# A change to a kernel

A Trainium2 kernel in Tile for eight cores. Each change is traced through the code before it is run; then its result is given, and at the end why.

## The reference

~~~python
import jax, jax.numpy as jnp
from jax import lax
import numpy as np
D_MODEL = 1024
BATCH = 1
SEQ = 512
DEPTH = 2
N_MIXERS = 2
N_A = (DEPTH + 1) // 2
N_B = DEPTH // 2
D_FF = 2816
LRU_WIDTH = D_MODEL
LRU_HEADS = 16
LRU_HEAD_DIM = LRU_WIDTH // LRU_HEADS
LRU_C = 8.0
CONV_WIDTH = 4
SG_WIDTH = D_MODEL
SG_HEADS = 8
SG_HEAD_DIM = SG_WIDTH // SG_HEADS
CHUNK = 128
NORM_EPS = 1e-6
kernel_name = "hybrid_rglru_chunked_gmlp_macaron"
def rms_norm(x, g):
    xf = x.astype(jnp.float32)
    y = xf * lax.rsqrt(jnp.mean(xf * xf, axis=-1, keepdims=True) + NORM_EPS)
    return (y * g.astype(jnp.float32)).astype(x.dtype)
def swiglu(x, w_in, w_out):
    g, u = jnp.split(x @ w_in, 2, axis=-1)
    return (jax.nn.silu(g) * u) @ w_out
def causal_depthwise_conv(x, w, b):
    k_width = w.shape[0]
    s = x.shape[1]
    xp = jnp.pad(x, ((0, 0), (k_width - 1, 0), (0, 0)))
    out = b + xp[:, 0:s] * w[0]
    for k in range(1, k_width):
        out = out + xp[:, k:k + s] * w[k]
    return out
def block_diag_linear(x, w, b):
    bsz, s, _ = x.shape
    h, dh, _ = w.shape
    xh = x.reshape(bsz, s, h, dh)
    return (jnp.einsum('bshi,hij->bshj', xh, w) + b).reshape(bsz, s, h * dh)
def rg_lru(x, w_a, b_a, w_x, b_x, lam):
    f32 = jnp.float32
    xf = x.astype(f32)
    gate_a = jax.nn.sigmoid(block_diag_linear(xf, w_a.astype(f32), b_a.astype(f32)))
    gate_x = jax.nn.sigmoid(block_diag_linear(xf, w_x.astype(f32), b_x.astype(f32)))
    log_a = -LRU_C * gate_a * jax.nn.softplus(-lam.astype(f32))
    a = jnp.exp(log_a)
    mult = jnp.sqrt(-jnp.expm1(2.0 * log_a))
    bx = xf * gate_x * mult
    def combine(left, right):
        a_l, b_l = left
        a_r, b_r = right
        return a_l * a_r, a_r * b_l + b_r
    _, h = lax.associative_scan(combine, (a, bx), axis=1)
    return h.astype(x.dtype)
def recurrent_mixer(x, w_in, conv_w, conv_b, gate_a_w, gate_a_b, gate_x_w, gate_x_b, lam, w_out):
    y, r = jnp.split(x @ w_in, 2, axis=-1)
    y = jax.nn.gelu(y)
    r = causal_depthwise_conv(r, conv_w, conv_b)
    h = rg_lru(r, gate_a_w, gate_a_b, gate_x_w, gate_x_b, lam)
    return (y * h) @ w_out
def spatial_gating_mixer(x, w_in, v_norm, w_s, b_s, w_out):
    bsz, s, _ = x.shape
    u, v = jnp.split(jax.nn.gelu(x @ w_in), 2, axis=-1)
    v = rms_norm(v, v_norm)
    h, p, _ = w_s.shape
    c = v.shape[-1] // h
    vc = v.reshape(bsz, s // p, p, h, c)
    causal = jnp.tril(jnp.ones((p, p), dtype=bool))
    ws = jnp.where(causal[None], w_s, jnp.zeros_like(w_s))
    sg = jnp.einsum('hpq,bnqhc->bnphc', ws, vc) + b_s.T[:, :, None]
    sg = sg.reshape(bsz, s, h * c)
    return (u * sg) @ w_out
def setup_float32(seed: int = 0) -> dict:
    key = jax.random.key(0)
    ks = jax.random.split(key, 32)
    f32 = jnp.float32
    def nrm(k, shape, fan_in):
        return jax.random.normal(k, shape, f32) * (fan_in ** -0.5)
    def gain(k, shape):
        return 1.0 + 0.05 * jax.random.normal(k, shape, f32)
    def small(k, shape):
        return 0.01 * jax.random.normal(k, shape, f32)
    x = jax.random.normal(ks[0], (BATCH, SEQ, D_MODEL), f32)
    a0 = jax.random.uniform(ks[14], (N_A, LRU_WIDTH), f32, 0.9, 0.999)
    p0 = a0 ** (1.0 / LRU_C)
    rec_lambda = jnp.log(p0) - jnp.log1p(-p0)
    return {
        "x": x,
        "ffn1_norm": gain(ks[1], (DEPTH, D_MODEL)),
        "ffn1_w_in": nrm(ks[2], (DEPTH, D_MODEL, 2 * D_FF), D_MODEL),
        "ffn1_w_out": nrm(ks[3], (DEPTH, D_FF, D_MODEL), D_FF),
        "mix_norm": gain(ks[4], (DEPTH, D_MODEL)),
        "ffn2_norm": gain(ks[5], (DEPTH, D_MODEL)),
        "ffn2_w_in": nrm(ks[6], (DEPTH, D_MODEL, 2 * D_FF), D_MODEL),
        "ffn2_w_out": nrm(ks[7], (DEPTH, D_FF, D_MODEL), D_FF),
        "rec_w_in": nrm(ks[8], (N_A, D_MODEL, 2 * LRU_WIDTH), D_MODEL),
        "rec_conv_w": nrm(ks[9], (N_A, CONV_WIDTH, LRU_WIDTH), CONV_WIDTH),
        "rec_conv_b": small(ks[10], (N_A, LRU_WIDTH)),
        "rec_gate_a_w": nrm(ks[11], (N_A, LRU_HEADS, LRU_HEAD_DIM, LRU_HEAD_DIM), LRU_HEAD_DIM),
        "rec_gate_a_b": small(ks[12], (N_A, LRU_HEADS, LRU_HEAD_DIM)),
        "rec_gate_x_w": nrm(ks[13], (N_A, LRU_HEADS, LRU_HEAD_DIM, LRU_HEAD_DIM), LRU_HEAD_DIM),
        "rec_gate_x_b": small(ks[15], (N_A, LRU_HEADS, LRU_HEAD_DIM)),
        "rec_lambda": rec_lambda,
        "rec_w_out": nrm(ks[16], (N_A, LRU_WIDTH, D_MODEL), LRU_WIDTH),
        "sg_w_in": nrm(ks[17], (N_B, D_MODEL, 2 * SG_WIDTH), D_MODEL),
        "sg_v_norm": gain(ks[18], (N_B, SG_WIDTH)),
        "sg_w_s": nrm(ks[19], (N_B, SG_HEADS, CHUNK, CHUNK), CHUNK),
        "sg_b_s": 1.0 + 0.1 * jax.random.normal(ks[20], (N_B, SG_HEADS, CHUNK), f32),
        "sg_w_out": nrm(ks[21], (N_B, SG_WIDTH, D_MODEL), SG_WIDTH),
        "final_norm": gain(ks[22], (D_MODEL,)),
    }
def reference_float32(x, ffn1_norm, ffn1_w_in, ffn1_w_out, mix_norm, ffn2_norm, ffn2_w_in, ffn2_w_out,
              rec_w_in, rec_conv_w, rec_conv_b, rec_gate_a_w, rec_gate_a_b, rec_gate_x_w, rec_gate_x_b,
              rec_lambda, rec_w_out, sg_w_in, sg_v_norm, sg_w_s, sg_b_s, sg_w_out, final_norm):
    h = x
    for i in range(DEPTH):
        h = h + 0.5 * swiglu(rms_norm(h, ffn1_norm[i]), ffn1_w_in[i], ffn1_w_out[i])
        hn = rms_norm(h, mix_norm[i])
        j = i // N_MIXERS
        if i % N_MIXERS == 0:
            m = recurrent_mixer(hn, rec_w_in[j], rec_conv_w[j], rec_conv_b[j], rec_gate_a_w[j], rec_gate_a_b[j],
                                rec_gate_x_w[j], rec_gate_x_b[j], rec_lambda[j], rec_w_out[j])
        else:
            m = spatial_gating_mixer(hn, sg_w_in[j], sg_v_norm[j], sg_w_s[j], sg_b_s[j], sg_w_out[j])
        h = h + m
        h = h + 0.5 * swiglu(rms_norm(h, ffn2_norm[i]), ffn2_w_in[i], ffn2_w_out[i])
    return rms_norm(h, final_norm)
_drawn_inputs = setup_float32
def setup_float32(seed=0):
    import zlib
    import numpy as np
    out = dict(_drawn_inputs(seed))
    spreads = {}
    factors = {'rec_gate_a_b': 48.25, 'rec_gate_x_b': 32.603, 'sg_v_norm': 3.62}
    for name, (base, spread) in spreads.items():
        noise = np.random.default_rng([zlib.crc32(name.encode()), seed]).standard_normal(out[name].shape)
        drawn = base * np.exp(spread * noise) if base else spread * noise
        out[name] = __import__('jax').numpy.asarray(drawn.astype(out[name].dtype))
    for name, factor in factors.items():
        out[name] = (out[name] * factor).astype(out[name].dtype)
    return out
def setup_inputs():
    return {k: jnp.asarray(v).astype(jnp.bfloat16) for k, v in setup_float32(0).items()}
def reference(**inputs):
    out = reference_float32(**{k: v.astype(jnp.float32) for k, v in inputs.items()})
    return jax.tree.map(lambda v: v.astype(jnp.bfloat16), out)
~~~

## The kernel

This version passes the check below. Parts that the changes do not touch are left out, as marked.

~~~python
import heapq
from concourse import mybir
import concourse.bass as bass
from concourse.masks import make_identity
BF = mybir.dt.bfloat16
F32 = mybir.dt.float32
I32 = mybir.dt.int32
ALU = mybir.AluOpType
ACTF = mybir.ActivationFunctionType
AX = mybir.AxisListType
NCH = 4
T = 128
D = 1024
KT = 8
FF = 352
EPS = 1e-6
NS = 6
MAGIC = 1597063007.0
NA, NB, NK = 0.9411765, 0.4705882, 1.00173
NQ = (NK * NB) ** 0.5
RA, RB, RC = -3.1477206393832047, 4.454175598622117, 0.4335691566076589
GROUP = [list(range(8))]
ALL = ("core_a", "core_b", "hbm")
def input_shard_spec():
    return {
        "ffn1_w_out": (None, ALL, None),
        "ffn2_w_out": (None, ALL, None),
        "rec_conv_w": (None, None, ALL),
        "rec_conv_b": (None, ALL),
        "rec_gate_a_w": (None, ALL, None, None),
        "rec_gate_a_b": (None, ALL, None),
        "rec_gate_x_w": (None, ALL, None, None),
        "rec_gate_x_b": (None, ALL, None),
        "rec_lambda": (None, ALL),
        "rec_w_out": (None, ALL, None),
        "sg_v_norm": (None, ALL),
        "sg_w_s": (None, ALL, None, None),
        "sg_b_s": (None, ALL, None),
        "sg_w_out": (None, ALL, None),
    }
class Buf:
    def __init__(self, pool, tag, shape, dt, bufs):
        self.pool, self.tag, self.shape, self.dt, self.bufs = pool, tag, shape, dt, bufs
        self.t = None
    def __getitem__(self, k):
        return self.t[k]
class Corners:
    def __init__(self, bank):
        self.bank, self.free = bank, [0, 1, 2]
    def tile(self, shape, dt, **_):
        i = self.free.pop(0)
        ap = self.bank[0:shape[0], i]
        return Corner((ap if dt == F32 else ap.bitcast(dt))[:, 0:shape[1]], i)
    def give(self, t):
        self.free.append(t.i)
class Corner:
    def __init__(self, ap, i):
        self.ap, self.i = ap, i
    def __getitem__(self, k):
        return self.ap[k]
class Op:
    __slots__ = ("eng", "dur", "fn", "deps", "lat", "c", "bonus", "bufs", "end", "n", "succ", "ready", "idx", "tail", "prio", "late")
class Plan:
    AFTER = {"PE": 0.2, "ACT": 0.145, "DVE": 0.13, "POOL": 0.1, "SP": 0.0}
    ENGINES = ("PE", "ACT", "DVE", "POOL", "SP")
    TICK = 3.413
    def __init__(self, fill):
        self.ops = []
        self.fill = fill
    def op(self, eng, dur, fn, deps=(), bufs=(), lat=0.0, c=0, bonus=0.0):
        o = Op()
        o.eng, o.dur, o.fn, o.lat = eng, dur, fn, lat
        o.deps = [d for d in deps if d is not None]
        o.bufs = list(bufs)
        o.c, o.bonus = c, bonus
        o.succ = []
        o.idx = len(self.ops)
        o.late = lat > 1 and dur < 0.2 and eng == "POOL"
        for d in o.deps:
            d.succ.append(o)
        self.ops.append(o)
        return o
    def _delay(self, a, b):
        if a.eng == "PE" == b.eng:
            return 0.0
        return self.AFTER[a.eng] + a.lat
    def play(self, step, noise, emit):
# ... lines 88 to 106 left out
        while done < len(ops):
# ... lines 108 to 116 left out
            for e in self.ENGINES:
# ... lines 118 to 150 left out
                for b in o.bufs:
                    if id(b) not in taken:
                        taken.add(id(b))
                        slots[b.tag] = slots.get(b.tag, 0) + 1
                        if emit:
                            b.t = b.pool.tile(b.shape, b.dt, name=b.tag, tag=b.tag, bufs=b.bufs)
# ... lines 157 to 177 left out
    def run(self):
        tries = [(step, noise) for step in (4.0, 5.0, 6.0) for noise in range(8)]
        best = min(tries, key=lambda t: self.play(*t, False))
        return self.play(*best, True)
def kernel(tc, ins, outs):
    nc = tc.nc
    out = outs[0]
    pid = nc.sync.partition_id()
    pid_act = nc.scalar.partition_id()
    with (
        tc.sbuf_pool(name="wt", bufs=1) as wp,
        tc.sbuf_pool(name="wk", bufs=1) as wk,
        tc.psum_pool(name="ps", bufs=1) as pp,
        tc.manual_schedule(),
    ):
        build(tc, nc, ins, out, pid, pid_act, wp, wk, pp)
def build(tc, nc, ins, out, pid, pid_act, wp, wk, pp):
    act_, dve, pe, pool, sp = nc.scalar, nc.vector, nc.tensor, nc.gpsimd, nc.sync
    x0 = wp.tile([128, D], BF, name="x0")
    hn0 = wp.tile([128, KT, T], BF, name="hn0")
    n1 = wp.tile([16, 128], BF, name="n1")
    prA = wp.tile([24, 128], BF, name="prA")
    prB = wp.tile([24, 128], BF, name="prB")
    xown = wp.tile([64, D], BF, name="xown")
    warm = wp.tile([128, 512], BF, name="warm")
    dummy = wp.tile([128, 1], F32, name="dummy")
    dve.memset(warm[:], 0.0)
    dve.memset(dummy[:], 0.0)
    for hh in range(2):
        sp.dma_start(out=x0[:, hh * 512:(hh + 1) * 512], in_=ins["x"][0, 0:T, hh * 512:(hh + 1) * 512])
    act_.activation(dummy[:], dummy[:], ACTF.Silu)
    act_.dma_start(out=n1[:], in_=ins["ffn1_norm"].rearrange("l (k p) -> (l k) p", p=128))
    xr = ins["x"][0].rearrange("(c s) d -> c s d", c=NCH)
    act_.dma_start(out=xown[:], in_=xr[:, bass.ds(pid_act * 16, 16), :])
    win, wout, mwin, mwout = {}, {}, {}, {}
    for key in ("f10", "f20", "f11", "f21"):
        win[key] = wp.tile([128, KT, 2, 384], BF, name=f"wi_{key}")
        wout[key] = wp.tile([128, 3, D], BF, name=f"wo_{key}")
    for key in ("rec", "sg"):
        mwin[key] = wp.tile([128, KT, 2, 128], BF, name=f"mwi_{key}")
        mwout[key] = wp.tile([128, D], BF, name=f"mwo_{key}")
    ident = wp.tile([128, 128], BF, name="ident")
    make_identity(nc, ident[:])
    for key in ("f10", "f20", "f11", "f21"):
        dve.memset(win[key][:, :, :, FF:384], 0.0)
    paced = []
    def load(out, in_, pace=True):
        d = sp.dma_start(out=out, in_=in_)
        if pace:
            if len(paced) >= 2:
                tc.add_manual_dep(d.ins, paced[-2].ins.name, mybir.DependencyInfo(
                    mybir.DependencyClass.Sync, mybir.DependencyReason.DATA), reason="pace")
            paced.append(d)
    def load_in(key, wi, l, gu, hh, pace=True):
        src = wi[l].rearrange("(k p) f -> p k f", p=128)
        load(win[key][:, hh * 4:(hh + 1) * 4, gu, 0:FF],
             src[:, hh * 4:(hh + 1) * 4, bass.ds(pid * FF + gu * 2816, FF)], pace)
    def load_out(key, wo, l, pace=True):
        load(wout[key][:, 0:2, :], wo[l, 0:256, :].rearrange("(k p) d -> p k d", p=128), pace)
        load(wout[key][0:96, 2, :], wo[l, 256:352, :], pace)
    def load_mix(key, wi, wo):
        src = wi[0].rearrange("(k p) f -> p k f", p=128)
        for gu in range(2):
            load(mwin[key][:, :, gu, :], src[:, :, bass.ds(pid * 128 + gu * 1024, 128)])
        load(mwout[key][:], wo[0])
    def load_ffn(key, wi, wo, l, pace=True):
        for gu in range(2):
            for hh in range(2):
                load_in(key, wi, l, gu, hh, pace)
        load_out(key, wo, l, pace)
    w1i, w1o, w2i, w2o = ins["ffn1_w_in"], ins["ffn1_w_out"], ins["ffn2_w_in"], ins["ffn2_w_out"]
    load_ffn("f10", w1i, w1o, 0, False)
    load_mix("rec", ins["rec_w_in"], ins["rec_w_out"])
    load(prB[0:16, :], ins["ffn2_norm"].rearrange("l (k p) -> (l k) p", p=128))
    load(prB[16:24, :], ins["final_norm"].rearrange("(k p) -> k p", p=128))
    load_ffn("f20", w2i, w2o, 0)
    load_ffn("f11", w1i, w1o, 1)
    load_mix("sg", ins["sg_w_in"], ins["sg_w_out"])
    wsraw = wp.tile([128, 128], BF, name="wsraw")
    bs = wp.tile([1, 128], BF, name="bs")
    gv = wp.tile([128, 128], BF, name="gv")
    load(wsraw[:], ins["sg_w_s"][0, 0])
    load(bs[:], ins["sg_b_s"][0])
    load(gv[:], ins["sg_v_norm"][0:1, :].broadcast_to([128, 128]))
    load_ffn("f21", w2i, w2o, 1)
    ones = wp.tile([128, 128], BF, name="ones")
    dve.memset(ones[:], 1.0 / D)
    epst = wp.tile([128, 16], BF, name="epst")
    dve.memset(epst[:], 0.0)
    hi = 1.02519989013671875e-3
    dve.memset(epst[0:1, :], hi)
    dve.memset(epst[32:33, :], EPS * D - hi)
    gw = wp.tile([128, 256], BF, name="gw")
    dve.memset(gw[:], 0.0)
    one1 = wp.tile([1, 128], BF, name="one1")
    dve.memset(one1[:], 1.0)
    rbuf = wp.tile([128, 3 + NCH * T], BF, name="rbuf")
    dve.memset(rbuf[:, 0:3], 0.0)
    hscan = [wp.tile([128, T], F32, name=f"hs{c}") for c in range(NCH)]
    hown = [wp.tile([128, KT, 16], F32, name=f"h{c}") for c in range(NCH)]
    n1t = wp.tile([128, 16], F32, name="n1t")
    pta = wp.tile([128, 24], F32, name="pta")
    ptb = wp.tile([128, 24], F32, name="ptb")
    sp2 = wp.tile([128, 1], F32, name="sp2")
    sp2b = wp.tile([128, 1], F32, name="sp2b")
    sqb = wp.tile([128, 1], F32, name="sqb")
    dve.memset(sqb[:], -0.5 * NQ)
    rsd = [[wp.tile([128, 8, 16], F32, name=f"rsd{i}_{c}") for c in range(NCH)] for i in range(2)]
    hb = wp.tile([128, 2], F32, name="hb")
    gvh = wp.tile([128, 128], F32, name="gvh")
    wsm = wp.tile([128, 128], BF, name="wsm")
    wsT = wp.tile([128, 128], BF, name="wsT")
    cdiag = wp.tile([128, 4, 128], BF, name="cdiag")
    adst = [[wp.tile([128, 8, 128], BF, name=f"ad{s}_{c}") for c in range(NCH)] for s in range(2)]
    gdst = [[wp.tile([128, 8, 128], BF, name=f"gd{s}_{c}") for c in range(NCH)] for s in range(2)]
    odst = [gdst[(NS - 1) % 2][c][:].rearrange("p r f -> p (r f)") for c in range(NCH)]
    sdst = [wp.tile([128, 9], F32, name=f"sd_{c}") for c in range(NCH)]
    for c in range(NCH):
        dve.memset(sdst[c][:, 8:9], EPS)
    def ad(s, c):
        return adst[s % 2][c]
    def gd(s, c):
        return gdst[s % 2][c]
    shared = [t[:] for ts in adst + gdst + rsd for t in ts] + [t[:, 0:8] for t in sdst]
    with tc.collective(replica_groups=GROUP, shared_outs=shared, sems=2 * NS * NCH + 4 * NCH) as cc:
        sems = list(cc.sems)
        NROW = {"ffn1_norm": (n1t, 0), "ffn2_norm": (ptb, 0), "final_norm": (ptb, 16)}
        rows = (
            ("lam", ins["rec_lambda"][:, :]),
            ("conv_w", ins["rec_conv_w"][0]),
            ("conv_b", ins["rec_conv_b"][:, :]),
            ("ba", ins["rec_gate_a_b"].rearrange("o h d -> o (h d)")),
            ("bx", ins["rec_gate_x_b"].rearrange("o h d -> o (h d)")),
            ("mix_norm", ins["mix_norm"].rearrange("l (k p) -> (l k) p", p=128)),
        )
        row = 0
        gwr = wp.tile([128, 2, 64], BF, name="gwr")
        prA_loads = []
        bank = pp.tile([128, 4, 128], F32, name="bank")
        junk_ps = bank[:, 3]
        corners = Corners(bank)
        def fill():
            for _ in range(4):
                pe.matmul(junk_ps, warm[:, 0:128], warm[:, 0:128], start=True, stop=True)
        P = Plan(fill)
        def B(tag, shape, dt=F32, bufs=2):
            return Buf(wk, tag, shape, dt, bufs)
        def PB(tag, shape, dt=F32, bufs=2):
            return Buf(pp, tag, shape, dt, bufs)
        def col(nm, i=0):
            t, r = NROW[nm]
            return t[:, r + i:r + i + 1]
        def cols8(nm, l=0):
            t, r = NROW[nm]
            return t[:, r + 8 * l:r + 8 * l + 8]
        def send(src_ap, dst_ap, **kw):
            sem = sems.pop()
            inc = cc.remote_dma_broadcast_einops(dst_ap, src_ap, remote_sem=sem, **kw)
            cc.wait_inc(sem, inc, acquire=[dst_ap])
        def rsqrt(v, dep, p, n, c, bonus, vbufs):
            cost = 0.065 + n / 960.0
            y = B("rsy0" + str(n), [p, n], I32, 3)
            o = P.op("DVE", cost, lambda: dve.tensor_scalar(y[:], v().bitcast(I32), -0.5, MAGIC, ALU.mult, ALU.add),
                     [dep], [y] + vbufs, c=c, bonus=bonus)
# ... lines 342 to 344 left out
            o = P.op("DVE", cost, lambda: dve.tensor_tensor(t[:], yap(), yap(), ALU.mult), [o], [t, y], **kw)
            o = P.op("DVE", cost, lambda: dve.tensor_tensor(z[:], t[:], v(), ALU.mult), [o], [t, z] + vbufs, **kw)
            o = P.op("DVE", cost, lambda: dve.scalar_tensor_tensor(w[:], z[:], RA, z[:], ALU.add, ALU.mult), [o], [z, w], **kw)
            o = P.op("DVE", cost, lambda: dve.scalar_tensor_tensor(r[:], w[:], RB, yap(), ALU.add, ALU.mult), [o], [w, r, y], **kw)
# ... lines 349 to 362 left out
        ops_n1 = P.op("DVE", 0.1, lambda: dve.tensor_scalar(n1t[:], np1[:], RC, None, ALU.mult), [o], [np1], bonus=900)
        def load_op(t):
            return P.op("SP", 0.0, lambda: None, [], lat=t, bonus=1000)
# ... lines 366 to 368 left out
        bn = 50
# ... lines 370 to 372 left out
        o = P.op("DVE", 0.07, lambda: dve.scalar_tensor_tensor(v[:], ss[:, 0:1], EPS, ss[:, 1:2], ALU.add, ALU.add), osq, [ss, v], bonus=bn)
        rs, o = rsqrt(lambda: v[:], o, 128, 1, 0, bn, [v])
        o = P.op("DVE", 0.2, lambda: dve.tensor_scalar(dg[:], ident[:], rs[:], None, ALU.mult), [o], [dg, rs], bonus=bn)
        hn_ready = []
        for half in range(2):
            xp = PB("y", [128, 4, 128], F32, 3)
            def mm(xp=xp, half=half):
                for k in range(4):
                    kk = half * 4 + k
                    pe.matmul(xp[:, k, :], x0[:, kk * 128:(kk + 1) * 128], dg[:], start=True, stop=True)
            om = P.op("PE", 0.3, mm, [o], [xp, dg], bonus=bn)
            if half == 0:
                oe = P.op("DVE", 0.6, lambda xp=xp: dve.tensor_tensor(
                    hn0[:, 0:4, :], xp[:], n1t[:, 0:4].unsqueeze(2).broadcast_to([128, 4, 128]), ALU.mult),
                    [om, ops_n1], [xp], bonus=bn)
            else:
                def ev(xp=xp):
                    for k in range(4):
                        act_.activation(hn0[:, 4 + k, :], xp[:, k, :], ACTF.Copy, scale=n1t[:, 4 + k:5 + k])
# ... lines 392 to 395 left out
        def xot():
            for k in range(KT):
                pe.transpose(xo[:, k, :], xown[:, k * 128:(k + 1) * 128], ident[0:64, 0:64])
        o = P.op("PE", 0.5, xot, [ld], [xo], bonus=30)
        res_ready = [
            P.op("DVE", 0.2, lambda c=c: dve.tensor_copy(hown[c][:], xo[:, :, c * 16:(c + 1) * 16]), [o], [xo], bonus=30, c=(c - 1) % 4)
            for c in range(NCH)
        ]
        def params(raw, dst, n, lo, ng, deps):
            def cp():
                dve.tensor_scalar(dst[:, lo:lo + ng], prp[:, lo:lo + ng], RC, None, ALU.mult)
                if lo:
                    dve.tensor_copy(dst[:, 0:lo], prp[:, 0:lo])
            prp = Buf(corners, "m", [128, 24], BF, 3)
            o = P.op("PE", 0.1, lambda: pe.transpose(prp[:, 0:n], raw[0:n, :], ident[0:n, 0:n]), deps, [prp], bonus=10)
            return P.op("DVE", 0.2, cp, [o], [prp], bonus=10)
        p_ready = params(prA, pta, row, 8, 16, prA_loads + [load_op(11.5)])
        pB_ready = params(prB, ptb, 24, 0, 24, [load_op(18.0)])
        def rec_params():
            act_.activation(sp2[:], col("lam"), ACTF.Softplus, scale=-1.0)
            act_.activation(dummy[:], dummy[:], ACTF.Silu)
        osp = P.op("ACT", 2.8, rec_params, [p_ready])
        def rec_params2():
            dve.tensor_scalar(sp2b[:], sp2[:], 2.000002, None, ALU.mult)
            dve.tensor_scalar(sp2[:], sp2[:], 2.0, None, ALU.mult)
            dve.tensor_scalar(hb[:, 0:1], col("ba"), 0.5, None, ALU.mult)
            dve.tensor_scalar(hb[:, 1:2], col("bx"), 0.5, None, ALU.mult)
            for i in range(2):
                for h in range(2):
                    dve.tensor_copy(gw[h * 64:(h + 1) * 64, i * 128 + h * 64:i * 128 + (h + 1) * 64],
                                    gwr[h * 64:(h + 1) * 64, i, :])
            for j in range(4):
                dve.tensor_scalar(cdiag[:, j, :], ident[:], col("conv_w", j), None, ALU.mult)
        rec_ready = P.op("DVE", 1.5, rec_params2, [osp, load_op(13.5)] + gw_loads)
        ld = load_op(50.0)
        o = P.op("POOL", 0.4, lambda: pool.affine_select(
            out=wsm[:], in_=wsraw[:], pattern=[[-1, 128]], compare_op=ALU.is_ge, fill=0.0, base=0, channel_multiplier=1), [ld])
        wsp = Buf(corners, "m", [128, 128], BF, 3)
        o = P.op("PE", 0.1, lambda: pe.transpose(wsp[:], wsm[:], ident[:]), [o], [wsp])
        def sgp():
            dve.tensor_copy(wsT[:], wsp[:])
            dve.tensor_scalar(gvh[:], gv[:], 0.5 * RC, None, ALU.mult)
        sg_ready = P.op("DVE", 0.4, sgp, [o], [wsp])
        def rhs(s, c, k):
            if s == 0 and c == 0:
                return hn0[:, k, :]
            return gd(s - 1, c)[:].rearrange("p r (k t) -> p k r t", k=KT)[:, k]
        def out_proj(s, c, dep, a, acts, w, nk, scale, odeps=[]):
            ysend = B("ysend", [128, 8, 128], BF, 3)
            evs = []
            for half in range(2):
                y = PB("y", [128, 4, 128], F32, 3)
                def mm(half=half, y=y):
                    for m in range(4):
                        mo = (half * 4 + m) * 128
                        for k in range(nk):
                            r = 96 if k == 2 else 128
                            lhsT = w[0:r, k, mo:mo + 128] if nk > 1 else w[:, mo:mo + 128]
                            pe.matmul(y[:, m, :], lhsT, acts(k)[0:r], start=(k == 0), stop=(k == nk - 1))
                o = P.op("PE", 4 * nk * 0.067, mm, [dep] + odeps, [y, a], c=c)
                def ev(half=half, y=y):
                    yv = ysend[:].rearrange("p s (m t) -> p m s t", m=KT)
                    act_.activation(yv[:, half * 4:(half + 1) * 4], y[:].rearrange("p m (s t) -> p m s t", s=8),
                                    ACTF.Copy, scale=scale)
                evs.append(P.op("ACT", 0.48, ev, [o], [y, ysend], c=c, bonus=2))
            return P.op("POOL", 0.1, lambda: send(ysend[:], ad(s, c)[:], rearrange="R p S f -> S p R f"),
                        evs, [ysend], lat=1.5, c=c, bonus=20)
        def in_proj(s, c, deps, w, gu, m, ps, sl):
            def mm():
                for k in range(KT):
                    pe.matmul(sl(ps), w[:, k, gu, m * 128:(m + 1) * 128], rhs(s, c, k), start=(k == 0), stop=(k == KT - 1))
            return P.op("PE", KT * 0.067, mm, deps, [ps], c=c)
        def ffn(s, c, key, scale, deps, udeps=[], odeps=[]):
            w = win[key]
            g = PB("g", [128, 3, 128])
            u = PB("u", [128, 3, 128])
            og = [in_proj(s, c, deps, w, 0, m, g, lambda ps, m=m: ps[:, m, :]) for m in range(3)]
            ou = [in_proj(s, c, deps + og + udeps, w, 1, m, u, lambda ps, m=m: ps[:, m, :]) for m in range(3)]
            sg = B("sgt", [128, 3, 128], F32, 2)
            a = B("act", [128, 3, 128], BF, 2)
            o = P.op("ACT", 0.4, lambda: act_.activation(sg[:], g[:], ACTF.Silu), og, [g, sg], c=c)
            o = P.op("DVE", 0.47, lambda: dve.tensor_tensor(a[:], sg[:], u[:], ALU.mult), [o] + ou, [sg, u, a], c=c, bonus=2)
            return out_proj(s, c, o, a, lambda k: a[:, k, :], wout[key], 3, scale, odeps)
        def scaled(ps, i, s, c, deps, nm, later):
            x = B(nm + "x", [128, T])
            rs = rsd[s // 3][c][:].rearrange("p r t -> p (r t)")
            if not later:
                return x, P.op("DVE", 0.2, lambda: dve.tensor_tensor(x[:], ps[:, i, :], rs, ALU.mult), deps, [ps, x], c=c)
            raw = B(nm + "raw", [128, T])
            o = P.op("ACT", 0.16, lambda: act_.activation(raw[:], ps[:, i, :], ACTF.Copy), deps[:1], [ps, raw], c=c)
            return x, P.op("POOL", 0.41, lambda: pool.tensor_tensor(x[:], raw[:], rs, ALU.mult), [o] + deps[1:], [raw, x], c=c)
        def gelu2(x, dep, nm, odt, c):
            x2, z2, th = (B(nm + q, [128, T]) for q in ("x2", "z2", "th"))
            g2 = B(nm + "g2", [128, T], odt)
            o = P.op("ACT", 0.2, lambda: act_.activation(x2[:], x[:], ACTF.Square), [dep], [x, x2], c=c)
            o = P.op("DVE", 0.2, lambda: dve.scalar_tensor_tensor(z2[:], x2[:], 1.0 / 0.044715, x[:], ALU.add, ALU.mult), [o], [x2, z2, x], c=c)
            o = P.op("ACT", 0.2, lambda: act_.activation(th[:], z2[:], ACTF.Tanh, scale=0.7978845608028654 * 0.044715), [o], [z2, th], c=c)
            o = P.op("DVE", 0.2, lambda: dve.scalar_tensor_tensor(g2[:], th[:], 1.0, x[:], ALU.add, ALU.mult), [o], [th, x, g2], c=c)
            return g2, o
        def gelu2_pool(x, dep, nm, c):
            x2, z, z2, th, th1, g2 = (B(nm + q, [128, T]) for q in ("x2", "z", "z2", "th", "th1", "g2"))
            o = P.op("ACT", 0.2, lambda: act_.activation(x2[:], x[:], ACTF.Square), [dep], [x, x2], c=c)
            o = P.op("ACT", 0.2, lambda: act_.activation(z[:], x2[:], ACTF.Copy, scale=0.044715, bias=1.0), [o], [x2, z], c=c)
            o = P.op("POOL", 0.41, lambda: pool.tensor_tensor(z2[:], z[:], x[:], ALU.mult), [o], [z, z2, x], c=c)
            o = P.op("ACT", 0.2, lambda: act_.activation(th[:], z2[:], ACTF.Tanh, scale=0.7978845608028654), [o], [z2, th], c=c)
            o = P.op("POOL", 0.27, lambda: pool.tensor_scalar(th1[:], th[:], 1.0, 1.0, ALU.mult, ALU.add), [o], [th, th1], c=c)
            o = P.op("POOL", 0.41, lambda: pool.tensor_tensor(g2[:], th1[:], x[:], ALU.mult), [o], [th1, x, g2], c=c)
            return g2, o
        scan_dep = [None]
        conv_dep = [None]
        def rec(s, c, deps, ors):
            w = mwin["rec"]
            ps = PB("g", [128, 2, 128])
            opr = in_proj(s, c, deps, w, 1, 0, ps, lambda p: p[:, 1, :])
            opy = in_proj(s, c, deps + [opr], w, 0, 0, ps, lambda p: p[:, 0, :])
            off = 3 + c * T
            rs = rsd[0][c][:].rearrange("p r t -> p (r t)")
            o = P.op("DVE", 0.2, lambda: dve.tensor_tensor(rbuf[:, off:off + T], ps[:, 1, :], rs, ALU.mult), [opr, ors], [ps], c=c, bonus=2)
# ... lines 514 to 516 left out
            def conv():
                for j in range(4):
                    b = off - 3 + j
                    pe.matmul(gp[:, 2, :], cdiag[:, j, :], rbuf[:, b:b + T], start=(j == 0), stop=(j == 3))
            o = P.op("PE", 0.27, conv, [o, prev, rec_ready], [gp], c=c, bonus=5)
            rcb = B("rcb", [128, T], BF)
            orc = P.op("ACT", 0.25, lambda: act_.activation(rcb[:], gp[:, 2, :], ACTF.Identity, bias=col("conv_b")), [o], [gp, rcb], c=c)
            def gates():
                for i in range(2):
                    pe.matmul(gp[:, i, :], gw[:, i * 128:(i + 1) * 128], rcb[:], start=True, stop=True)
            ogt = P.op("PE", 0.14, gates, [orc], [gp, rcb], c=c, bonus=5)
            ta, tx, tp, sq, ys, y1, e1, nr, av, tx1, m1, m2, w1, bx = (B(q, [128, T]) for q in (
                "ta", "tx", "tp", "nsq", "nys", "ny1", "ne1", "nr", "av", "tx1", "m1", "m2", "w1", "bx"))
            kw = dict(c=c, bonus=2)
            o = P.op("ACT", 0.25, lambda: act_.activation(ta[:], gp[:, 0, :], ACTF.Tanh, bias=hb[:, 0:1], scale=0.5), [ogt], [gp, ta], **kw)
            otp = P.op("ACT", 0.3, lambda: act_.activation(tp[:], ta[:], ACTF.Tanh, bias=sp2b[:], scale=sp2[:]), [o], [ta, tp], **kw)
            otx = P.op("ACT", 0.25, lambda: act_.activation(tx[:], gp[:, 1, :], ACTF.Tanh, bias=hb[:, 1:2], scale=0.5), [ogt], [gp, tx], c=c)
            o = P.op("POOL", 0.27, lambda: pool.tensor_scalar(tx1[:], tx[:], 1.0, 1.0, ALU.mult, ALU.add), [otx], [tx, tx1], c=c)
            om1 = P.op("POOL", 0.41, lambda: pool.tensor_tensor(m1[:], tx1[:], rcb[:], ALU.mult), [o], [tx1, m1, rcb], c=c)
            osq = P.op("ACT", 0.3, lambda: act_.activation(sq[:], tp[:], ACTF.Square, bias=sqb[:], scale=NQ), [otp], [tp, sq], **kw)
            oys = P.op("ACT", 0.2, lambda: act_.activation(ys[:], tp[:], ACTF.Copy, bias=NA, scale=-NB), [otp], [tp, ys], **kw)
            o = P.op("DVE", 0.2, lambda: dve.scalar_tensor_tensor(y1[:], sq[:], NK * (2.0 - NA - 0.25 * NB), ys[:], ALU.add, ALU.mult), [osq, oys], [sq, ys, y1], **kw)
            o = P.op("DVE", 0.2, lambda: dve.scalar_tensor_tensor(e1[:], tp[:], 1.0, y1[:], ALU.add, ALU.mult), [o], [tp, y1, e1], **kw)
            onr = P.op("DVE", 0.2, lambda: dve.scalar_tensor_tensor(nr[:], e1[:], -2.0, y1[:], ALU.add, ALU.mult), [o], [e1, y1, nr], **kw)
            oav = P.op("ACT", 0.2, lambda: act_.activation(av[:], nr[:], ACTF.Copy, bias=-1.0, scale=-2.0), [onr], [nr, av], **kw)
            om2 = P.op("POOL", 0.41, lambda: pool.tensor_tensor(m2[:], m1[:], tp[:], ALU.mult), [otp, om1], [tp, m1, m2], **kw)
            o1 = P.op("DVE", 0.2, lambda: dve.scalar_tensor_tensor(w1[:], m2[:], -RC, nr[:], ALU.mult, ALU.mult), [onr, om2], [nr, m2, w1], **kw)
            y, oy = rsqrt(lambda: tp[:], otp, 128, T, c, 2, [tp])
            o = P.op("DVE", 0.2, lambda: dve.tensor_tensor(bx[:], w1[:], y[:], ALU.mult), [oy, o1], [y, w1, bx], **kw)
            osc = P.op("DVE", 0.38, lambda: dve.tensor_tensor_scan(
                hscan[c][:], av[:], bx[:], 0.0 if c == 0 else hscan[c - 1][:, T - 1:T], ALU.mult, ALU.add),
                [o, oav, scan_dep[0]], [av, bx], c=c)
            scan_dep[0] = osc
            xy, oxy = scaled(ps, 0, s - 1, c, [opy, ors], "ry", True)
            g2, og = gelu2_pool(xy, oxy, "ry", c)
            a = B("ract", [128, T], BF)
            o = P.op("DVE", 0.2, lambda: dve.scalar_tensor_tensor(a[:], g2[:], 0.5, hscan[c][:], ALU.mult, ALU.mult), [osc, og], [g2, a], c=c)
            return out_proj(s, c, o, a, lambda k: a[:], mwout["rec"], 1, 1.0)
        def sgm(s, c, deps, ors):
            w = mwin["sg"]
            ps = PB("g", [128, 2, 128])
            opv = in_proj(s, c, deps, w, 1, 0, ps, lambda p: p[:, 1, :])
            opu = in_proj(s, c, deps + [opv], w, 0, 0, ps, lambda p: p[:, 0, :])
            xv, oxv = scaled(ps, 1, s - 1, c, [opv, ors], "sv", False)
            vt, ov = gelu2(xv, oxv, "sv", BF, c)
            v2 = PB("u", [128, 128], BF)
            ot = P.op("PE", 0.1, lambda: pe.transpose(v2[:], vt[:], ident[:]), [ov], [vt, v2], c=c, bonus=5)
            junk, st, ms = B("sjunk", [128, T]), B("st", [128, 1]), B("sms", [128, 1])
            o = P.op("ACT", 0.2, lambda: act_.activation(junk[:], v2[:], ACTF.Square, scale=0.5 / 32.0, accum_out=st[:]), [ot], [v2, junk, st], c=c)
            o = P.op("POOL", 0.1, lambda: send(st[:], sdst[c][:, 0:8], repeat="R p f -> S p (R f)"), [o], [st], lat=1.3, c=c, bonus=20)
            xu, oxu = scaled(ps, 0, s - 1, c, [opu, ors], "ry", True)
            u2, ou = gelu2_pool(xu, oxu, "ry", c)
            o = P.op("DVE", 0.1, lambda: dve.tensor_reduce(ms[:], sdst[c][:], AX.X, ALU.add), [o], [ms], c=c)
            rstd, o = rsqrt(lambda: ms[:], o, 128, 1, c, 2, [ms])
            vn = B("svn", [128, T], BF)
            o = P.op("DVE", 0.2, lambda: dve.scalar_tensor_tensor(vn[:], v2[:], rstd[:], gvh[:], ALU.mult, ALU.mult), [o, sg_ready], [v2, rstd, vn], c=c)
            sps = Buf(corners, "m", [128, 128], F32, 3)
            def spat():
                pe.matmul(sps[:], one1[:], bs[:], start=True, stop=False)
                pe.matmul(sps[:], vn[:], wsT[:], start=False, stop=True)
            o = P.op("PE", 0.35, spat, [o], [sps, vn], c=c, bonus=5)
            a = B("ract", [128, T], BF)
            o = P.op("DVE", 0.2, lambda: dve.scalar_tensor_tensor(a[:], u2[:], 0.5, sps[:], ALU.mult, ALU.mult), [o, ou], [u2, sps, a], c=c)
            return out_proj(s, c, o, a, lambda k: a[:], mwout["sg"], 1, 1.0)
        def owner(s, c, gname, gl, dep):
            bn = 8
            d = ad(s, c)
            t1, t2, t3 = B("t1", [128, 4, 128], BF), B("t2", [128, 2, 128], BF), B("t3", [128, 128])
            h = hown[c]
            o = P.op("DVE", 0.335, lambda: dve.tensor_tensor(t1[:], d[:, 0:4], d[:, 4:8], ALU.add), [dep], [t1], c=c, bonus=bn)
            o = P.op("DVE", 0.2, lambda: dve.tensor_tensor(t2[:], t1[:, 0:2], t1[:, 2:4], ALU.add), [o], [t1, t2], c=c, bonus=bn)
            o = P.op("DVE", 0.2, lambda: dve.tensor_tensor(t3[:], t2[:, 0], t2[:, 1], ALU.add), [o], [t2, t3], c=c, bonus=bn)
            hf = h[:].rearrange("p k t -> p (k t)")
            oh = P.op("DVE", 0.2, lambda: dve.tensor_tensor(hf, hf, t3[:], ALU.add), [o, res_ready[c]], [t3], c=c, bonus=bn)
            return norm(s, c, gname, gl, oh)
        def norm(s, c, gname, gl, oh):
            bn = 8
            h = hown[c]
            sq = B("hsq", [128, KT, 16], BF)
            osq = P.op("ACT", 0.2, lambda: act_.activation(sq[:], h[:], ACTF.Square), [oh], [sq], c=c, bonus=bn)
            last = s == NS - 1
            late = s in (0, NS - 2 - 1)
            gready = {"ffn1_norm": ops_n1, "mix_norm": p_ready}.get(gname, pB_ready)
            if late:
                hgb = B("hnsend", [128, KT, 16], BF, 3)
                o = P.op("DVE", 0.2, lambda: dve.tensor_tensor(
                    hgb[:], h[:], cols8(gname, gl).unsqueeze(2).broadcast_to([128, KT, 16]), ALU.mult), [oh, gready], [hgb], c=c, bonus=bn)
                sent = P.op("POOL", 0.1, lambda: send(hgb[:].rearrange("p k t -> p (k t)"), gd(s, c)[:], repeat="R p f -> S p R f"),
                            [o], [hgb], lat=1.5, c=c, bonus=20)
            else:
                hg = B("hgl" if last else "hg", [128, KT, 16], BF if last else F32)
                ohg = P.op("POOL", 0.41, lambda: pool.tensor_tensor(
                    hg[:], h[:], cols8(gname, gl).unsqueeze(2).broadcast_to([128, KT, 16]), ALU.mult), [oh, gready], [hg], c=c, bonus=bn)
            if last:
                return final(c, sq, osq, hg, ohg)
            nps = Buf(corners, "m", [128, 16], F32, 3)
            def nmm():
                pe.matmul(nps[:], ones[:], epst[:], start=True, stop=False)
                for k in range(KT):
                    pe.matmul(nps[:], ones[:], sq[:, k, :], start=False, stop=(k == KT - 1))
            o = P.op("PE", 0.22, nmm, [osq], [nps, sq], c=c, bonus=bn + 10)
            rstd, o = rsqrt(lambda: nps[:], o, 128, 16, c, bn, [nps])
            if late:
                o = P.op("POOL", 0.1, lambda: send(rstd[:], rsd[s // 3][c][:], repeat="R p f -> S p R f"),
                         [o], [rstd], lat=1.2, c=c, bonus=20)
                return sent, o
            hn = B("hnsend", [128, KT, 16], BF, 3)
            o = P.op("DVE", 0.2, lambda: dve.tensor_tensor(
                hn[:], hg[:], rstd[:].unsqueeze(1).broadcast_to([128, KT, 16]), ALU.mult), [o, ohg], [hn, hg, rstd], c=c, bonus=bn)
            return P.op("POOL", 0.1, lambda: send(hn[:].rearrange("p k t -> p (k t)"), gd(s, c)[:], repeat="R p f -> S p R f"),
                        [o], [hn], lat=1.5, c=c, bonus=20)
# ... lines 628 to 630 left out
            def nmm():
                pe.matmul(nps[:], epst[:], ones[:, 0:1], start=True, stop=False)
                for k in range(KT):
                    pe.matmul(nps[:], sq[:, k, :], ones[:, 0:1], start=False, stop=(k == KT - 1))
# ... lines 635 to 637 left out
            def tr():
                for k in range(KT):
                    pe.transpose(op[:, k * 128:(k + 1) * 128], hg[:, k, :], ident[:])
            ot = P.op("PE", 0.55, tr, [ohg], [op, hg], c=c, bonus=bn + 10)
            ob = B("ob", [16, D], BF)
            oa = P.op("DVE", 0.39, lambda: dve.tensor_scalar(ob[:, 0:512], op[:, 0:512], rstd[:], None, ALU.mult), [o, ot], [op, ob, rstd], c=c, bonus=bn)
# ... lines 644 to 664 left out
~~~

## The check

Each version is built for the chip and then run in the instruction-level simulator with its race detector on. The run must end, and the outputs must be finite and agree with the reference within bounds. A version can fail by a data race, a semaphore race, a deadlock, NaN or inf, wrong values, a read of memory that it has not written, or a refusal by the build. The simulator fills memory that was never written with NaN and refuses most reads of bytes that still belong to an earlier tile. Tile gives a tile its slot at its first write; tiles of one tag take their slots in the order in which the code first writes them, while other ready work may be reordered; a deadlock over slots is found when the kernel is built.

## Change 1, to the kernel above

~~~diff
--- before.py
+++ after.py
@@ -20,6 +20,7 @@
 NQ = (NK * NB) ** 0.5
 RA, RB, RC = -3.1477206393832047, 4.454175598622117, 0.4335691566076589
 GROUP = [list(range(8))]
+PE_SUM = [(s, c) for s in (1, 4) for c in range(NCH)] + [(5, 3)]
 ALL = ("core_a", "core_b", "hbm")
 def input_shard_spec():
     return {
@@ -215,7 +216,7 @@
         wout[key] = wp.tile([128, 3, D], BF, name=f"wo_{key}")
     for key in ("rec", "sg"):
         mwin[key] = wp.tile([128, KT, 2, 128], BF, name=f"mwi_{key}")
-        mwout[key] = wp.tile([128, D], BF, name=f"mwo_{key}")
+        mwout[key] = wp.tile([128, 1, D], BF, name=f"mwo_{key}")
     ident = wp.tile([128, 128], BF, name="ident")
     make_identity(nc, ident[:])
     for key in ("f10", "f20", "f11", "f21"):
@@ -239,7 +240,7 @@
         src = wi[0].rearrange("(k p) f -> p k f", p=128)
         for gu in range(2):
             load(mwin[key][:, :, gu, :], src[:, :, bass.ds(pid * 128 + gu * 1024, 128)])
-        load(mwout[key][:], wo[0])
+        load(mwout[key][:, 0, :], wo[0])
     def load_ffn(key, wi, wo, l, pace=True):
         for gu in range(2):
             for hh in range(2):
@@ -288,7 +289,7 @@
     wsm = wp.tile([128, 128], BF, name="wsm")
     wsT = wp.tile([128, 128], BF, name="wsT")
     cdiag = wp.tile([128, 4, 128], BF, name="cdiag")
-    adst = [[wp.tile([128, 8, 128], BF, name=f"ad{s}_{c}") for c in range(NCH)] for s in range(2)]
+    adst = [[wp.tile([128, 2, 8, 64], BF, name=f"ad{s}_{c}") for c in range(NCH)] for s in range(2)]
     gdst = [[wp.tile([128, 8, 128], BF, name=f"gd{s}_{c}") for c in range(NCH)] for s in range(2)]
     odst = [gdst[(NS - 1) % 2][c][:].rearrange("p r f -> p (r f)") for c in range(NCH)]
     sdst = [wp.tile([128, 9], F32, name=f"sd_{c}") for c in range(NCH)]
@@ -299,7 +300,7 @@
     def gd(s, c):
         return gdst[s % 2][c]
     shared = [t[:] for ts in adst + gdst + rsd for t in ts] + [t[:, 0:8] for t in sdst]
-    with tc.collective(replica_groups=GROUP, shared_outs=shared, sems=2 * NS * NCH + 4 * NCH) as cc:
+    with tc.collective(replica_groups=GROUP, shared_outs=shared, sems=3 * NS * NCH + 4 * NCH) as cc:
         sems = list(cc.sems)
         NROW = {"ffn1_norm": (n1t, 0), "ffn2_norm": (ptb, 0), "final_norm": (ptb, 16)}
         rows = (
@@ -440,26 +441,36 @@
             if s == 0 and c == 0:
                 return hn0[:, k, :]
             return gd(s - 1, c)[:].rearrange("p r (k t) -> p k r t", k=KT)[:, k]
-        def out_proj(s, c, dep, a, acts, w, nk, scale, odeps=[]):
-            ysend = B("ysend", [128, 8, 128], BF, 3)
-            evs = []
+        def out_proj(s, c, parts, w, scale, odeps=[]):
+            sent = []
             for half in range(2):
                 y = PB("y", [128, 4, 128], F32, 3)
-                def mm(half=half, y=y):
-                    for m in range(4):
-                        mo = (half * 4 + m) * 128
-                        for k in range(nk):
-                            r = 96 if k == 2 else 128
-                            lhsT = w[0:r, k, mo:mo + 128] if nk > 1 else w[:, mo:mo + 128]
-                            pe.matmul(y[:, m, :], lhsT, acts(k)[0:r], start=(k == 0), stop=(k == nk - 1))
-                o = P.op("PE", 4 * nk * 0.067, mm, [dep] + odeps, [y, a], c=c)
-                def ev(half=half, y=y):
-                    yv = ysend[:].rearrange("p s (m t) -> p m s t", m=KT)
-                    act_.activation(yv[:, half * 4:(half + 1) * 4], y[:].rearrange("p m (s t) -> p m s t", s=8),
-                                    ACTF.Copy, scale=scale)
-                evs.append(P.op("ACT", 0.48, ev, [o], [y, ysend], c=c, bonus=2))
-            return P.op("POOL", 0.1, lambda: send(ysend[:], ad(s, c)[:], rearrange="R p S f -> S p R f"),
-                        evs, [ysend], lat=1.5, c=c, bonus=20)
+                ysend = B("ysend", [128, 8, 64], BF, 6)
+                split = half == 0 and len(parts) > 1
+                groups = [[pt for pt in parts if pt[4] is not parts[-1][4]], [pt for pt in parts if pt[4] is parts[-1][4]]] if split else [parts]
+                steps = [(g, range(4)) for g in groups] if split else [(parts, (0, 1)), (parts, (2, 3))]
+                evs = []
+                o = None
+                for gi, (g, ms) in enumerate(steps):
+                    def mm(g=g, ms=ms, gi=gi, y=y, half=half):
+                        for x in ([(m, i) for i in range(len(g)) for m in ms] if split else [(m, i) for m in ms for i in range(len(g))]):
+                            m, i = x
+                            a, ap, rows, k, _ = g[i]
+                            mo = (half * 4 + m) * 128
+                            start = (gi == 0 and x == (0, 0)) if split else i == 0
+                            stop = (gi == 1 and x == (3, len(g) - 1)) if split else i == len(g) - 1
+                            pe.matmul(y[:, m, :], w[0:rows, k, mo:mo + 128], ap(), start=start, stop=stop)
+                    o = P.op("PE", len(ms) * len(g) * 0.067, mm, [o] + [pt[4] for pt in g] + odeps, [y] + [pt[0] for pt in g], c=c)
+                    if split and gi == 0:
+                        continue
+                    lo, hi = (0, 4) if split else (ms[0], ms[-1] + 1)
+                    def ev(y=y, ysend=ysend, lo=lo, hi=hi):
+                        yv = ysend[:].rearrange("p s (m t) -> p m s t", m=4)
+                        act_.activation(yv[:, lo:hi], y[:, lo:hi].rearrange("p m (s t) -> p m s t", s=8), ACTF.Copy, scale=scale)
+                    evs.append(P.op("ACT", 0.051 + (hi - lo) * 0.107, ev, [o], [y, ysend], c=c, bonus=2))
+                sent.append(P.op("POOL", 0.1, lambda ysend=ysend, half=half: send(
+                    ysend[:], ad(s, c)[:, half], rearrange="R p S f -> S p R f"), evs, [ysend], lat=1.15 if half else 1.2, c=c, bonus=20))
+            return sent
         def in_proj(s, c, deps, w, gu, m, ps, sl):
             def mm():
                 for k in range(KT):
@@ -467,15 +478,25 @@
             return P.op("PE", KT * 0.067, mm, deps, [ps], c=c)
         def ffn(s, c, key, scale, deps, udeps=[], odeps=[]):
             w = win[key]
-            g = PB("g", [128, 3, 128])
-            u = PB("u", [128, 3, 128])
-            og = [in_proj(s, c, deps, w, 0, m, g, lambda ps, m=m: ps[:, m, :]) for m in range(3)]
-            ou = [in_proj(s, c, deps + og + udeps, w, 1, m, u, lambda ps, m=m: ps[:, m, :]) for m in range(3)]
-            sg = B("sgt", [128, 3, 128], F32, 2)
-            a = B("act", [128, 3, 128], BF, 2)
-            o = P.op("ACT", 0.4, lambda: act_.activation(sg[:], g[:], ACTF.Silu), og, [g, sg], c=c)
-            o = P.op("DVE", 0.47, lambda: dve.tensor_tensor(a[:], sg[:], u[:], ALU.mult), [o] + ou, [sg, u, a], c=c, bonus=2)
-            return out_proj(s, c, o, a, lambda k: a[:, k, :], wout[key], 3, scale, odeps)
+            g, u = PB("g", [128, 3, 128]), PB("u", [128, 3, 128])
+            sg, a = B("sgt", [128, 3, 128], F32, 3), B("act", [128, 3, 128], BF, 3)
+            o = None
+            parts = []
+            for ms in ((0, 1), (2,)):
+                lo, hi = ms[0], ms[-1] + 1
+                for m in ms:
+                    o = in_proj(s, c, deps + [o], w, 0, m, g, lambda ps, m=m: ps[:, m, :])
+                n = 0.0014 * 128 * len(ms)
+                og = P.op("ACT", 0.051 + (hi - lo) * 0.107, lambda lo=lo, hi=hi: act_.activation(sg[:, lo:hi], g[:, lo:hi], ACTF.Silu),
+                          [o], [g, sg], c=c)
+                for m in ms:
+                    o = in_proj(s, c, deps + [o] + udeps, w, 1, m, u, lambda ps, m=m: ps[:, m, :])
+                ou = P.op("DVE", 0.065 + (hi - lo) * 0.135, lambda lo=lo, hi=hi: dve.tensor_tensor(a[:, lo:hi], sg[:, lo:hi], u[:, lo:hi], ALU.mult),
+                          [og, o], [sg, u, a], c=c, bonus=2)
+                for m in ms:
+                    r = 96 if m == 2 else 128
+                    parts.append((a, lambda m=m, r=r: a[0:r, m, :], r, m, ou))
+            return out_proj(s, c, parts, wout[key], scale, odeps)
         def scaled(ps, i, s, c, deps, nm, later):
             x = B(nm + "x", [128, T])
             rs = rsd[s // 3][c][:].rearrange("p r t -> p (r t)")
@@ -551,7 +572,7 @@
             g2, og = gelu2_pool(xy, oxy, "ry", c)
             a = B("ract", [128, T], BF)
             o = P.op("DVE", 0.2, lambda: dve.scalar_tensor_tensor(a[:], g2[:], 0.5, hscan[c][:], ALU.mult, ALU.mult), [osc, og], [g2, a], c=c)
-            return out_proj(s, c, o, a, lambda k: a[:], mwout["rec"], 1, 1.0)
+            return out_proj(s, c, [(a, lambda: a[:], 128, 0, o)], mwout["rec"], 1.0)
         def sgm(s, c, deps, ors):
             w = mwin["sg"]
             ps = PB("g", [128, 2, 128])
@@ -577,17 +598,29 @@
             o = P.op("PE", 0.35, spat, [o], [sps, vn], c=c, bonus=5)
             a = B("ract", [128, T], BF)
             o = P.op("DVE", 0.2, lambda: dve.scalar_tensor_tensor(a[:], u2[:], 0.5, sps[:], ALU.mult, ALU.mult), [o, ou], [u2, sps, a], c=c)
-            return out_proj(s, c, o, a, lambda k: a[:], mwout["sg"], 1, 1.0)
+            return out_proj(s, c, [(a, lambda: a[:], 128, 0, o)], mwout["sg"], 1.0)
         def owner(s, c, gname, gl, dep):
             bn = 8
             d = ad(s, c)
-            t1, t2, t3 = B("t1", [128, 4, 128], BF), B("t2", [128, 2, 128], BF), B("t3", [128, 128])
             h = hown[c]
-            o = P.op("DVE", 0.335, lambda: dve.tensor_tensor(t1[:], d[:, 0:4], d[:, 4:8], ALU.add), [dep], [t1], c=c, bonus=bn)
-            o = P.op("DVE", 0.2, lambda: dve.tensor_tensor(t2[:], t1[:, 0:2], t1[:, 2:4], ALU.add), [o], [t1, t2], c=c, bonus=bn)
-            o = P.op("DVE", 0.2, lambda: dve.tensor_tensor(t3[:], t2[:, 0], t2[:, 1], ALU.add), [o], [t2, t3], c=c, bonus=bn)
             hf = h[:].rearrange("p k t -> p (k t)")
-            oh = P.op("DVE", 0.2, lambda: dve.tensor_tensor(hf, hf, t3[:], ALU.add), [o, res_ready[c]], [t3], c=c, bonus=bn)
+            if (s, c) in PE_SUM:
+                ps = Buf(corners, "m", [128, 128], F32, 3)
+                o = None
+                for half in range(2):
+                    def mm(half=half):
+                        for r in range(8):
+                            pe.matmul(ps[:, half * 64:half * 64 + 64], ident[:], d[:, half, r], start=(r == 0), stop=(r == 7))
+                    o = P.op("PE", 0.3, mm, [dep[half], o], [ps], c=c, bonus=bn + 10)
+                oh = P.op("DVE", 0.2, lambda: dve.tensor_tensor(hf, hf, ps[:], ALU.add), [o, res_ready[c]], [ps], c=c, bonus=bn)
+            else:
+                t1, t2, t3 = B("t1", [128, 4, 2, 64], BF), B("t2", [128, 2, 128], BF), B("t3", [128, 128])
+                o1 = [P.op("DVE", 0.2, lambda half=half: dve.tensor_tensor(t1[:, :, half], d[:, half, 0:4], d[:, half, 4:8], ALU.add),
+                           [dep[half]], [t1], c=c, bonus=bn) for half in range(2)]
+                t1f = lambda a, b: t1[:, a:b].rearrange("p r h f -> p r (h f)")
+                o = P.op("DVE", 0.2, lambda: dve.tensor_tensor(t2[:], t1f(0, 2), t1f(2, 4), ALU.add), o1, [t1, t2], c=c, bonus=bn)
+                o = P.op("DVE", 0.2, lambda: dve.tensor_tensor(t3[:], t2[:, 0], t2[:, 1], ALU.add), [o], [t2, t3], c=c, bonus=bn)
+                oh = P.op("DVE", 0.2, lambda: dve.tensor_tensor(hf, hf, t3[:], ALU.add), [o, res_ready[c]], [t3], c=c, bonus=bn)
             return norm(s, c, gname, gl, oh)
         def norm(s, c, gname, gl, oh):
             bn = 8
~~~

### Trace

1. Hunks in order.
 - `PE_SUM` is new: (1,0..3), (4,0..3) and (5,3).
 - `mwout` becomes [128,1,D], and its load goes to `[:, 0, :]`.
 - `adst` becomes [128,2,8,64], so halves are outermost and the bytes are unchanged.
 - The collective's `sems` goes from 64 to 88.
 - `out_proj` takes `parts` and uses two `ysend` tiles of [128,8,64] with 6 bufs. It makes two sends, and in half 0 of an FFN it splits the contraction over two PE ops.
 - `ffn` is chunked (0,1) then (2,). Tags "sgt" and "act" have 3 bufs.
 - `rec` and `sgm` pass one part each.
 - `owner` sums on PE into a corner of `bank` for `PE_SUM`; otherwise it sums on DVE with a [128,4,2,64] `t1`.

2. `mwout`. `load(mwout[key][:, 0, :], wo[0])` writes [128,1024] from a 128-row shard. The reader is `w[0:rows, k, mo:mo + 128]` with rows 128 and k 0. Every byte read is loaded under that name.

3. Semaphores. `send` pops one each. Sends of `ad` are now 2 × 24 = 48, `gd` for s 0 to 4 takes 20, `rstd` for s 0 and 3 takes 8, and `st` takes 4, which is 80. That leaves 8 of 88 for the sends not counted here, those of `final` among them, whose lines are partly left out. The old budget was 64 with 56 counted the same way, so the remainder is the same 8. Each send has its own semaphore, so no wait can be met by another half's increment.

4. Layout of halves. `ysend[:].rearrange("p s (m t) -> p m s t", m=4)` gives f = m·16 + t. Receiver column half·64 + m·16 + t equals (half·4+m)·16 + t, which is `hf`'s k·16 + t. In `t1f` the (h f) merge gives the same order. The DVE shapes are [128,4,64] for each `t1` write and [128,2,128] for `t2`, so they agree.

5. PE sum. For half 0, r = 0 starts and r = 7 stops on columns 0:64; half 1 does the same on 64:128. Could another corner's `start=True` break it? The Trainium skill's PSUM page says a `first_mm` clears the whole bank's written bits but not the data. Each eight-matmul group lies inside one op's function, so it runs unbroken in PE's queue, and a later start leaves the finished half's data intact. The operands are legal: `ident` and `d` are bf16 in SBUF, the output is PSUM, and the DVE add takes one PSUM input.

6. Corner slots. A `PE_SUM` op holds a corner from half 0 until the add. Does half 1 need a corner to arrive? It needs `y`, `ysend` and `send` only; `sps` was released before `out_proj` began. No cycle is seen in these lines; `play` is partly left out.

7. Reuse of `ad`. The s=3 sends write the slot that PE reads at s=1. The chain is PE sum, `oh`, `norm`, `send` of gd(1), the remote in_proj of s=2, and later s=3. The new PE reader lies on that chain through `oh`, so the overwrite follows the read.

8. `ffn` chunks. Chunk (0,1): g m=0,1, Silu on `g[:, 0:2]`, u m=0,1, product into `a[:, 0:2]`, two parts with the same `ou`. Chunk (2,): one part, 96 rows. Silu of columns 0:2 and the matmul of m=2 share a bank; Tile orders same-bank accesses of two engines within one tensor. The start for m=2 clears bits only, and m=0,1 are complete, so their data stand.

9. `out_proj`, half 0 of an FFN, as intended. There are three parts, so `split` is true. groups[0] holds k=0,1 and groups[1] holds k=2. `steps` is two ops, each over m 0 to 3. The intended flags are a single start at gi=0, x=(0,0), and a single stop at gi=1, x=(3,0). One start in a bank, with later columns overwriting on clear bits, is an idiom the PSUM page allows. Under those flags the sums would be right.

10. Which `split` does `mm` see when it runs? The signature is `def mm(g=g, ms=ms, gi=gi, y=y, half=half)`. `split` is not among the defaults, so it is read from the enclosing `out_proj` at call time. `P.op` only stores it: `o.eng, o.dur, o.fn, o.lat = eng, dur, fn, lat`. Emission comes from `run`, by `self.play(*best, True)` over the completed list `ops`; building the op does not call it.

11. By the time the plan runs, `out_proj` has finished its loop. The last iteration had half = 1, where `split = half == 0 and len(parts) > 1` is False. Every `mm` of that call, half 0 included, therefore sees `split` False. The `steps` list and the `continue` were evaluated during the loop with True, so the op structure is split while the flags are unsplit.

12. Half 0 by hand. Op gi=0 has g = parts k=0,1 and takes the order (m,i). m=0: i=0 start True, stop False; i=1 start False, stop True. m=1 to 3 likewise. `y[:, m]` now holds the sum over k=0,1.
 Op gi=1 has g = the k=2 part and len 1. For m=0 to 3, i=0 gives `start = i == 0`, True, and stop True. Each such matmul clears the bank's bits and overwrites `y[:, m]`. The k=0,1 sum is replaced by the 96-row k=2 product alone.
 `ev` then copies that to `ysend` and it is sent.

13. Half 1 by hand. `split` is False both at build and at run. Step (0,1) does m=0 with i=0,1,2, start at 0 and stop at 2; m=1 likewise. Step (2,3) does the rest. All three parts add up. `rec` and `sgm` have one part, so split is always False there and start and stop are both true, which is correct.

14. Size of the loss. In all four FFNs, for output channels 0 to 511, 256 of this core's 352 hidden rows are dropped, and the same happens on every core. That is about 73% of the hidden contributions in half of the channels. The values stay finite, and every byte was written before it was read. Nothing normalises the loss away, since the FFN terms enter `hown` directly.

15. Weighing. The overwritten partial sums are certain on every schedule, because the late-bound name has the same final value whatever the order. The race, slot and semaphore suspicions closed in steps 3 to 8, and nothing found makes the build refuse the kernel. The forecast is a run that ends with finite outputs that disagree with the reference by far more than rounding.

Verdict before the run: it gives wrong values (chance of passing: 3 in 100).

### Result

The version gave wrong values.

~~~text
AssertionError: relative error 3.815453e-01 > 2e-2
assert 0.38154532364236826 < 0.02
~~~

## Trying a fix

Steps 10 to 12 found the fault: `mm` reads `split` late as False, so in half 0 the k=2 matmuls start again and overwrite the k=0,1 sums. The error 0.3815 against 0.02 fits the loss in step 14. Binding `split` as a default restores the intended flags.

~~~diff
--- before.py
+++ after.py
@@ -453,5 +453,5 @@
                 o = None
                 for gi, (g, ms) in enumerate(steps):
-                    def mm(g=g, ms=ms, gi=gi, y=y, half=half):
+                    def mm(g=g, ms=ms, gi=gi, y=y, half=half, split=split):
                         for x in ([(m, i) for i in range(len(g)) for m in ms] if split else [(m, i) for m in ms for i in range(len(g))]):
                             m, i = x
~~~

Half 0 then has one start, at (0, 0) of the first op. The other columns overwrite on clear bits, and the k=1 and k=2 matmuls add. Each `y` has its own bank, so work between the two ops cannot clear it. Ops, tiles, sends and planned costs stay as they were. The remaining risks are a check that objects to one stop for four column blocks, or a second value error hidden by the first; both seem small. Chance of passing: 93 in 100.

The patched version passed the check.

The pass confirms that binding `split` cures the fault: the flags now match the two-op structure, and half 0 keeps its k=0,1 sum. The patched version was not run on a chip. The patch adds no ordering and gives up neither an overlap nor a part of the change. No other printed closure in the change shows the same slip. The run did not test the PE sum, the halved sends or the chunked FFN singly.

## Why change 1 failed

The deciding rules are Python's late binding, visible in the code, and the Trainium skill's PSUM page: a matmul with `first_mm` overwrites. Before the change, `mm` bound `half` and `y`, and the other names that it took from `out_proj`, such as `nk` and `w`, did not vary between the halves. A chip would compute the same wrong sums; the failing version was not run there.

The trace in hindsight. The forecast was right. Steps 10 to 12 decided it, and they hold.

The recount agrees: 48 + 20 + 8 + 4 = 80 sends counted, 88 semaphores, 8 left for the rest; 256 of 352 rows is about 73%. Step 6 rested partly on `play`, and step 3 left `final` open.

The patched version keeps the halved sends, the PE sum and the chunked FFN. Its pass settles in the simulator the doubts of steps 3 to 8 about semaphores, layout, corners and reuse of `ad`. It also bears out step 9, that the intended flags give right sums. The trace named no second fault.

To carry over. Where a matmul closure is stored in a loop and emitted after it, check that every loop-varying name it reads, flags that choose `start` and `stop` included, is bound when it is defined; a stale flag can restart an accumulation and drop its earlier part.
